# A change to a kernel

A Trainium2 kernel in raw Bass. Each change is traced through the code before it is run; then its result is given, and at the end why.

## The inputs

From the reference program:

~~~python
D_MODEL = 2048
BATCH = 1
SEQ = 512
DEPTH = 1
DEC_BATCH = 1
DEC_SEQ = 32
PAST_LEN = 512
CHUNK = 64
CONV_DIM = D_MODEL // 2
CONV_WIDTH = 31
GLA_HEADS = 4
GLA_DK = D_MODEL // 16
GLA_DV = D_MODEL // 8
GLA_RANK = 16
GLA_TAU = 16.0
QK_DIM = GLA_HEADS * GLA_DK
V_DIM = GLA_HEADS * GLA_DV
IN_COLS = 2 * CONV_DIM + 2 * QK_DIM + 2 * V_DIM + GLA_RANK
PEER_HEADS = 8
PEER_NKEYS = 128
PEER_TOPK = 16
PEER_DKEY = 256
PEER_BLOCK = 128
N_EXPERTS = PEER_NKEYS * PEER_NKEYS
LN_EPS = 1e-5
ALPHA = (2.0 * DEPTH) ** 0.25
BETA = (8.0 * DEPTH) ** -0.25
kernel_name = 'hymba_conformer_gla_peer_stream'
_drawn_inputs = setup_inputs
def setup_inputs(seed: int = 0) -> dict:
    key = jax.random.key(seed)
    ks = jax.random.split(key, 24)
    nrm = lambda i, shape, s: jax.random.normal(ks[i], shape, jnp.float32) * s
    dsc = D_MODEL ** -0.5
    w_in = jnp.concatenate([
        nrm(0, (DEPTH, D_MODEL, CONV_DIM), dsc * BETA),
        nrm(1, (DEPTH, D_MODEL, CONV_DIM), dsc),
        nrm(2, (DEPTH, D_MODEL, 2 * QK_DIM), dsc),
        nrm(3, (DEPTH, D_MODEL, V_DIM), dsc * BETA),
        nrm(4, (DEPTH, D_MODEL, V_DIM + GLA_RANK), dsc),
    ], axis=-1)
    return {
        'x_prompt': nrm(5, (BATCH, SEQ, D_MODEL), 1.0),
        'x_sample': nrm(6, (DEC_BATCH, DEC_SEQ, D_MODEL), 1.0),
        'state_conv': nrm(7, (DEPTH, DEC_BATCH, CONV_WIDTH - 1, CONV_DIM), 0.5),
        'state_gla': nrm(8, (DEPTH, DEC_BATCH, GLA_HEADS, GLA_DK, GLA_DV), 0.5),
        'w_in': w_in,
        'conv_w': nrm(9, (DEPTH, CONV_WIDTH, CONV_DIM), CONV_WIDTH ** -0.5),
        'conv_b': nrm(10, (DEPTH, CONV_DIM), 0.02),
        'conv_ln_g': 1.0 + nrm(11, (DEPTH, CONV_DIM), 0.02),
        'conv_ln_b': nrm(12, (DEPTH, CONV_DIM), 0.02),
        'gla_gate_w': nrm(13, (DEPTH, GLA_RANK, QK_DIM), GLA_RANK ** -0.5),
        'gla_gate_b': 1.0 + nrm(14, (DEPTH, QK_DIM), 0.1),
        'gla_norm_g': 1.0 + nrm(15, (DEPTH, V_DIM), 0.02),
        'w_out': nrm(16, (DEPTH, D_MODEL, D_MODEL), dsc * BETA),
        'ln1_g': 1.0 + nrm(17, (DEPTH, D_MODEL), 0.02),
        'ln1_b': nrm(18, (DEPTH, D_MODEL), 0.02),
        'peer_w_query': nrm(19, (DEPTH, D_MODEL, PEER_HEADS * PEER_DKEY), dsc),
        'peer_sub_keys': nrm(20, (DEPTH, PEER_HEADS, 2, PEER_NKEYS, PEER_DKEY // 2), (PEER_DKEY // 2) ** -0.5),
        'peer_u': nrm(21, (DEPTH, N_EXPERTS, D_MODEL), dsc),
        'peer_v': nrm(22, (DEPTH, N_EXPERTS, D_MODEL), BETA),
        'ln2_g': 1.0 + nrm(23, (DEPTH, D_MODEL), 0.02),
        'ln2_b': jax.random.normal(jax.random.fold_in(key, 99), (DEPTH, D_MODEL), jnp.float32) * 0.02,
    }
def setup_inputs(seed=0):
    import zlib
    import numpy as np
    out = dict(_drawn_inputs(seed))
    spreads = {}
    factors = {'conv_ln_g': 3.089,
     'conv_ln_b': 3.152,
     'gla_norm_g': 3.164,
     'ln2_g': 2.882,
     'ln2_b': 2.846}
    for name, (base, spread) in spreads.items():
        noise = np.random.default_rng([zlib.crc32(name.encode()), seed]).standard_normal(out[name].shape)
        drawn = base * np.exp(spread * noise) if base else spread * noise
        out[name] = __import__('jax').numpy.asarray(drawn.astype(out[name].dtype))
    for name, factor in factors.items():
        out[name] = (out[name] * factor).astype(out[name].dtype)
    return out
~~~

## The kernel

This version passes the check below. Parts that the changes do not touch are left out, as marked.

~~~python
from contextlib import ExitStack
import numpy as np
import concourse.bass as bass
from concourse import mybir
from concourse.alu_op_type import AluOpType as ALU
F32 = mybir.dt.float32
F32R = mybir.dt.float32r
BF16 = mybir.dt.bfloat16
U32 = mybir.dt.uint32
I32 = mybir.dt.int32
ACT = mybir.ActivationFunctionType
AX = mybir.AxisListType.X
P = 128
TP, TS = 512, 32
T = TP + TS
TH = T // 2
D = 2048
KT = D // P
CONV, CW = 1024, 31
CT = CONV // P
NPAD = CW - 1
EXT = NPAD + TP + NPAD + TS
YL = EXT - NPAD
HEADS, DK, DV, RANK = 4, 128, 256, 16
TAU = 16.0
CH = 64
NC = TP // CH
PH, NKEY, TOPK = 8, 128, 16
# ... lines 29 to 31 left out
GC = 32
# ... lines 33 to 65 left out
        self.before = dict(self.c.base)
# ... lines 67 to 76 left out
def program(nc, xT, w_in, w_f, w_out, w_q, u_t, v_t, conv_state, conv_w, conv_vec, gla_state,
            gate_w, gate_b, norm_g, ln_vec, sub_keys, ident_in, iota_in, masks_in,
            y_out, conv_p, conv_s, gla_p, gla_s, g_dram, h_dram, yf_dram, hf_dram):
    ctx = ExitStack()
    with ctx:
# ... lines 82 to 86 left out
        ROW = T * 4
# ... lines 88 to 93 left out
        xh = at("xh", [P, KT, T], F32R, X0)
        xl = at("xl", [P, KT, T], F32R, X1)
# ... lines 96 to 102 left out
        ident = at("ident", [P, P], F32, C0)
# ... lines 104 to 106 left out
        gb = at("gb", [P, HEADS], F32, C0 + 1632)
        ng = at("ng", [P, HEADS * 2], F32, C0 + 1664)
# ... lines 109 to 111 left out
        bcum = at("bcum", [P, T], F32, M0 + 6 * ROW)
        keep = at("keep", [P, T], F32, M0 + 7 * ROW)
        state = at("state", [P, NC + 1, DV], F32, M1)
        kdN = at("kdN", [CH, NC + 1, P], F32, M1 + 9216)
        dist0 = at("dist0", [P, T], F32, M1 + 9216 + 4608)
        qe = [at(f"qe{u}", [P, T], F32, M0 + (14 + u) * ROW) for u in range(2)]
        ke = [at(f"ke{u}", [P, T], F32, M1 + (14 + u) * ROW) for u in range(2)]
        masks = at("masks", [CH, 7, CH], F32, S0)
        gw = at("gw", [RANK, HEADS, P], F32, S0 + 1792)
        flr = at("flr", [RANK, T], F32, S0 + 3840)
        vN = at("vN", [CH, NC + 1, DV], F32, S0 + 6016)
        scT = at("scT", [CH, NC + 1, CH], F32, S0 + 15232)
        dist1 = at("dist1", [P, T], F32, S0 + 17536)
        s_new = at("s_new", [P, DV], F32, S0 + 19712)
        cwt = at("cwt", [P, CT, CW], F32, S0 + 20768)
        dist = [dist0, dist1]
        stmp = at("stmp", [CH, NC + 1, CH], F32, M1 + 9216)
# ... lines 129 to 169 left out
        OH = 2 * 4 * P * 2
        gst = [at("gst0", [P, P, GC], F32, M0 + 4 * ROW), at("gst1", [P, P, GC], F32, M1 + 4 * OH)]
        part = at("part", [P, T], BF16, M1 + 4 * OH + P * GC * 4)
# ... lines 173 to 183 left out
        ps = ctx.enter_context(nc.psum_tensor("ps", [P, 8, 512], F32))
# ... lines 185 to 188 left out
        mm = sem("tile_mm_done")
        x_hi, x_lo = sem("x_hi_split"), sem("x_lo_split")
        f_mm, f_out, z_out, ones_set = sem("f_mm"), sem("f_out"), sem("z_out"), sem("ones_set")
        dve, act = sem("dve_step"), sem("act_step")
        gz_mm, soft, gz_ra, gz_rd = sem("gate_mm"), sem("softplus"), sem("gate_read_act"), sem("gate_read_dve")
        vt_mm, vt_out, kt_mm, kt_out = sem("v_turned"), sem("v_out"), sem("k_turned"), sem("k_out")
        dist_s, decay_s, qke, sc_mm, sc_out = (
            sem("distances"), sem("decays"), sem("qk_decayed"), sem("score_mm"), sem("score_out"))
        qb_s, kd_s, p_mm, p_out, o_mm, o_out, rs_mm, head_out = (
# ... lines 198 to 201 left out
        sg_s, glu_s, yf_s, csq_s, csq_u, yf_st, cst_s, cmean_mm, stat_s, ycn_s, ysilu_s, mixh_s, mix_s, mixc_s = (
            sem("gate_sigmoid"), sem("glu_done"), sem("conv_done"), sem("conv_square"),
# ... lines 204 to 207 left out
        tap_s, hf_st, hf_in = sem("conv_tap"), sem("head_stored"), sem("heads_back")
# ... lines 209 to 213 left out
        inv_s, root_s = sem("inverse_variance"), sem("inverse_deviation")
# ... lines 215 to 226 left out
        NZ, NCV, NO, NQ = 6 * HEADS, 2 * CT, KT, 2 * PH
        A_OUT, A_Q, A_U = NZ + NCV, NZ + NCV + NO, NZ + NCV + NO + NQ
        BLK = 10
        assert BLK * HEADS == A_OUT and 2 * HEADS == CT
# ... lines 231 to 234 left out
        e_state, e_sample = NPAD + TP, NPAD + TP + NPAD
        def n_conv(c):
            return BLK * (c // 2) + 2 * (c % 2)
        def n_head(h, j):
            return BLK * h + 4 + j
        chunks = [(c, c * CH, CH) for c in range(NC)] + [(NC, TP, TS)]
        def parts(a):
            return a.rearrange("p (h t) -> p h t", h=2)
        def zr(u):
            return ps[:, 2 * u:2 * u + 2, 0:TH]
# ... lines 245 to 250 left out
        def _(sp):
# ... lines 252 to 263 left out
            for dst, src in ((ident, ident_in), (iota, iota_in), (cvec, conv_vec), (gb, gate_b), (ng, norm_g),
# ... lines 265 to 272 left out
            stream(w_in, 2, 1, (NZ + NCV) // 2)
# ... lines 274 to 278 left out
            sp.wait_ge(mm, A_Q)
# ... lines 280 to 315 left out
        def _(pool):
            nc.gpsimd.memset(ones[:], 1.0).then_inc(ones_set, 1)
            def lo(n, u, freed):
                pool.wait_ge(whi, n + 1)
                if freed is not None:
                    pool.wait_ge(mm, freed)
# ... lines 322 to 333 left out
            for k in range(KT):
                pool.wait_ge(x2h_s, k + 1)
                nc.gpsimd.tensor_tensor(xl[:, k], x2t[k % 4][:], f(xh[:, k]), ALU.subtract).then_inc(x2_s, 1)
# ... lines 337 to 340 left out
            pool.wait_ge(root_s, HEADS + 3)
# ... lines 342 to 346 left out
        def _(pe):
            mat = nc.tensor.matmul
            def job(u, n, ah, al, out, waits, first_k=None, ks=range(KT), begin=True, end=True):
                if begin:
                    pe.wait_ge(wlo, n + 1)
                    for s, v in waits:
                        pe.wait_ge(s, v)
                for k in ks:
                    if first_k:
                        first_k(k)
                    for w, m in ((wh, ah), (wh, al), (wl, ah)):
                        for h in range(2):
                            ins = mat(out[:, h], w[:, u, k], m[:, k, halves[h]],
                                      start=(begin and k == ks[0] and w is wh and m is ah),
                                      stop=(end and k == ks[-1] and w is wl))
                if end:
                    ins.then_inc(mm, 1)
            pe.sem_inc(g_mm, AHEAD)
            pe.wait_ge(wf_in, 16)
            for k in range(KT):
                if k % 4 == 0:
                    pe.wait_ge(x_in[k // 4], 16)
                for h in range(2):
                    ins = mat(ps[0:RANK, 4 + h, 0:TH], wf_raw[:, k], x_raw[:, k, halves[h]],
                              start=(k == 0), stop=(k == KT - 1))
            ins.then_inc(f_mm, 1)
            def mean_mm(s1, s2, b, wait, value, done):
                pe.wait_ge(wait, value)
                for j, s in enumerate((s1, s2)):
                    for i in range(2):
                        ins = mat(ps[:, b + 2 * j + i, 0:TH], ones[:], s[:, halves[i]], start=True, stop=True)
                ins.then_inc(done, 1)
            def conv_waits(c, gate):
                if c % 2:
                    return [(sg_s if gate else glu_s, c)]
                return [(z_out, 3 * c if gate else 3 * c - 1)] if c else []
            def conv_piece(h, i):
                if h + 1 == HEADS:
                    return
# ... lines 386 to 422 stand in the diff
                        if c == NC and l == 0:
                            continue
                        bank, col = (b, c * CH) if c < NC else (b + 1, 0)
# ... lines 426 to 451 stand in the diff
                    for c, t0, n in chunks:
                        o_ps = ps[:, 4 + v, t0:t0 + n] if c < NC else ps[:, 6, v * TS:(v + 1) * TS]
                        vs_ = slice(v * P, (v + 1) * P)
                        ins = mat(o_ps, vN[0:n, c, vs_], scT[0:n, c, 0:n], start=True, stop=(c == 0))
# ... lines 456 to 480 stand in the diff
                    pe.wait_ge(mix_s, 1 + (k >= 12))
                else:
                    pe.wait_ge(mixc_s, k + 1)
            for u in range(2):
                job(u, A_OUT + u, mh, ml, zr(u), [(stat_s, 1)], w_out_k, ks=range(CT, KT), end=False)
            for k in range(CT):
                for u in range(2):
                    job(u, A_OUT + u, mh, ml, zr(u), [], w_out_k, ks=range(k, k + 1), begin=False, end=(k == CT - 1))
            with pe.Fori(1, NO // 2) as i:
                for u in range(2):
                    job(u, i * 2 + (A_OUT + u), mh, ml, zr(u), [(r_s, i * 2 + (u - 1))])
            mean_mm(sum1, sum2, 4, rst_s, 1, rmean_mm)
            def x2_k(k):
                pe.wait_ge(x2_s, k + 1)
            def q_job(u, n):
                job(u, n + A_Q, xh, xl, zr(u), [(q_out, n - 1)])
            def key_scores(u, n):
                pe.wait_ge(q_out, n + 1)
                if not (isinstance(n, int) and n < 2):
                    pe.wait_ge(s_out, n - 1)
                for tt in range(TT):
                    m = P if tt < 4 else TS
                    o_ps = ps[0:m, 4 + 2 * u, tt * P:tt * P + P] if tt < 4 else ps[0:m, 5 + 2 * u, 0:P]
                    key = skT[:, n] if isinstance(n, int) else skT[:, bass.ds(n, 1)].rearrange("p o c -> p (o c)")
                    ins = mat(o_ps, qT[:, u, tt * P:tt * P + m], key, start=True, stop=True)
                ins.then_inc(s_mm, 1)
            for k in range(KT):
                for u in range(2):
                    job(u, A_Q + u, xh, xl, zr(u), [(r_s, NO)], x2_k, ks=range(k, k + 1), begin=(k == 0),
                        end=(k == KT - 1))
# ... lines 511 to 518 left out
            def u_tile(n, u):
                job(u, n + A_U, xh, xl, zr(u), [(h_out, n + 1)])
# ... lines 521 to 534 left out
            for a in range(3):
                for tt in range(TT):
                    m = P if tt < 4 else TS
                    src = picks[0:m, a, tt].rearrange("p h k -> p (h k)")
                    col = a * 4 * P + tt * P
                    dst = ps[:, 4 + a, tt * P:tt * P + m] if tt < 4 else ps[:, 7, a * TS:a * TS + m]
                    ins = nc.tensor.transpose(dst, src, ident[0:m, 0:m])
# ... lines 542 to 557 left out
            def v_tile(g, v, i, u):
                pe.wait_ge(wlo, (g * EG + (A_V + u + 1)) + i * 2)
                pe.wait_ge(w_s, g * EG + EG)
                for d in range(2):
# ... lines 562 to 564 left out
                    ins.then_inc(mm, 1)
# ... lines 566 to 572 left out
            for e in range(EG):
                pe.wait_ge(w_s, e + 1)
                for d in range(2):
                    ins = v_products(0, 0, d, e)
                    if e == EG - 1:
                        ins.then_inc(mm, 1)
# ... lines 579 to 586 left out
        def _(a):
            C = Counts(a)
            go = nc.scalar.activation
            def hi(n, u, freed):
                a.wait_ge(w_in_s[u], n * 8 + (16 - 8 * u))
                if freed is not None:
                    a.wait_ge(mm, freed)
                go(wh[:, u], wraw[:, u], ACT.Copy).then_inc(whi, 1)
# ... lines 595 to 597 left out
            for i in range(4):
                a.wait_ge(x_in[i], 16)
                go(xh[:, 4 * i:4 * i + 4], x_raw[:, 4 * i:4 * i + 4], ACT.Copy).then_inc(x_hi, 1)
            hi(0, 0, None)
            hi(1, 1, None)
            a.wait_ge(f_mm, 1)
            go(parts(flr[:]), ps[0:RANK, 4:6, 0:TH], ACT.Copy).then_inc(f_out, 1)
            a.wait_ge(consts_in, 16 * 9)
            def root(buf, n):
                a.wait_ge(inv_s, n + 1)
                go(buf[:], buf[:], ACT.Sqrt).then_inc(root_s, 1)
            def gla_state_in(h):
                a.dma_start(state[:, 0], gla_state[:, h]).then_inc(gs_in, 16)
            gla_state_in(0)
            a.wait_ge(x_lo, 4)
            a.dma_start(cst[:], conv_state).then_inc(cst_in, 16)
            def conv_value(c):
                n = n_conv(c)
                a.wait_ge(mm, n + 1)
                hi(n + 2, 0, None)
            def conv_gate(c):
                n, e = n_conv(c) + 1, c % 2
                a.wait_ge(mm, n + 1)
                if c >= 2:
                    a.wait_ge(yf_s, c - 1)
                go(ext[:, e, NPAD:NPAD + TH], ps[:, 2, 0:TH], ACT.Sigmoid)
                go(ext[:, e, NPAD + TH:e_state], ps[:, 3, 0:TP - TH], ACT.Sigmoid)
                go(ext[:, e, e_sample:EXT], ps[:, 3, TP - TH:TH], ACT.Sigmoid).then_inc(sg_s, 1)
                hi(n + 2, 1, None)
            def conv_square(c):
                a.wait_ge(yf_s, c + 1)
                a.dma_start(yf_dram[c], yfb[:, c % 2]).then_inc(yf_st, 16)
                if c:
                    a.wait_ge(csq_u, c)
                go(csq[:], yfb[:, c % 2], ACT.Square).then_inc(csq_s, 1)
# ... lines 633 to 670 stand in the diff
                if h + 1 < HEADS:
                    gla_state_in(h + 1)
                for v in range(2):
                    go(z[:, 2 + v, 0:TP], ps[:, 4 + v, :], ACT.Copy)
                    go(ke[v][:, 0:TP], ps[:, 4 + v, :], ACT.Square)
                go(z[:, 2:4, TP:T], ps[:, 6, 0:2 * TS].rearrange("p (v t) -> p v t", v=2), ACT.Copy)
                for v in range(2):
                    ins = go(ke[v][:, TP:T], ps[:, 6, v * TS:(v + 1) * TS], ACT.Square)
                ins.then_inc(o_out, 1)
                if not nxt:
                    root(csum2, h)
                    a.wait_ge(yf_st, 16 * CT)
                    a.dma_start(hf[:, 0:CT - 2], hf_dram).then_inc(hf_in, 16)
                    a.wait_ge(st_out, 32 * HEADS)
# ... lines 685 to 708 stand in the diff
            a.wait_ge(stat_s, 1)
            for i in range(2):
                a.wait_ge(hf_in, 16)
                go(mh[:, CT + 4 * i:CT + 4 * i + 4], hf[:, 4 * i:4 * i + 4], ACT.Copy).then_inc(mixh_s, 1)
            for c in range(CT + 1):
                if c < CT:
                    a.wait_ge(ycn_s, c + 1)
                    go(yf[:, c], yf[:, c], ACT.Silu, scale=cvec[:, 1, c:c + 1],
                       bias=cvec[:, 2, c:c + 1]).then_inc(ysilu_s, 1)
                if c:
                    a.wait_ge(ysilu_s, c)
                    go(mh[:, c - 1], yf[:, c - 1], ACT.Copy).then_inc(mixh_s, 1)
            with C.loop(NO // 2, {}) as i:
                for u in range(2):
                    n = i * 2 + u
                    a.wait_ge(mm, n + (A_OUT + 1))
                    hi(n + (A_OUT + 2), u, None)
                    a.wait_ge(r_s, n + 1)
                    a.wait_ge(rsq_u, n + 1)
                    go(sq[:], r1[:, bass.ds(n, 1)].rearrange("p o t -> p (o t)"), ACT.Square).then_inc(rsq_s, 1)
            root(sum2, HEADS + 1)
            for k in range(KT + 1):
                if k < KT:
                    a.wait_ge(x2n_s, k + 1)
                    go(x2t[k % 4][:], x2t[k % 4][:], ACT.Identity, scale=lvec[:, 0, k:k + 1],
                       bias=lvec[:, 1, k:k + 1]).then_inc(x2a_s, 1)
                if k:
                    a.wait_ge(x2a_s, k)
                    go(xh[:, k - 1], x2t[(k - 1) % 4][:], ACT.Copy).then_inc(x2h_s, 1)
            a.wait_ge(sc_set, 1)
            def q_evict(u, n, hi_next):
                a.wait_ge(mm, n + (A_Q + 1))
                if not (isinstance(n, int) and n < 2):
                    a.wait_ge(s_mm, n - 1)
                go(parts(qT[:, u]), zr(u), ACT.Copy).then_inc(q_out, 1)
                if hi_next:
                    hi(n + (A_Q + 2), u, None)
            def score_evict(n, slot, first=False):
# ... lines 747 to 749 left out
                go(sc[:, slot, 0:4].rearrange("p q k -> p (q k)"), ps[:, 4 + 2 * (slot % 2), :], ACT.Copy)
                go(sc[0:TS, slot, 4], ps[0:TS, 5 + 2 * (slot % 2), 0:P], ACT.Copy).then_inc(s_out, 1)
# ... lines 752 to 760 left out
            def u_tile(n, w, first):
                a.wait_ge(mm, n + (A_U + 1))
                if w % 2 == 0 and not first:
                    a.wait_ge(h_st[w // 2], (n - w) * 4)
                C.done(go(parts(hb[:, w // 2, w % 2]), zr(w % 2), ACT.Gelu), h_out)
                hi(n + (A_U + 2), w % 2, None)
# ... lines 767 to 779 left out
            go(picks[:, 0], picks[:, 0], ACT.Exp).then_inc(ge_s, 1)
            u_four(U_A - 1)
            a.wait_ge(pt_mm, 1)
            for j in range(3):
                go(picksT[:, j, 0:TP], ps[:, 4 + j, :], ACT.Copy)
            go(picksT[:, :, TP:T], ps[:, 7, 0:3 * TS].rearrange("p (a t) -> p a t", a=3), ACT.Copy).then_inc(pt_out, 1)
            def g_evict(c, b, q, stored):
# ... lines 787 to 789 left out
                C.done(go(gst[b][:, :, 4 * q:4 * q + 4].rearrange("p i t -> p t i"),
                          ps[:, 4 + q % 4, :].rearrange("p (t i) -> p t i", t=4), ACT.Copy), g_out)
# ... lines 792 to 808 left out
            for e in range(EG):
                a.wait_ge(wp_s, e + 1)
                go(Wh[0][:, e], wt[e % 2][:], ACT.Copy).then_inc(wh_s, 1)
            with a.Fori(0, (NG - 1) * EG // 2) as i:
                for u in range(2):
                    hi(i * 2 + (A_V + u + 2), u, i * 4 + (A_V + 2 * u + 2))
            for m in range(EG):
                n = (NG - 1) * EG + m
                if m + 2 < EG:
                    hi(A_V + n + 2, m % 2, A_V + 2 * n + 2)
# ... lines 819 to 823 left out
            root(fsum2, HEADS + 2)
            for k in range(KT):
# ... lines 826 to 829 left out
                go(acc[:, k], acc[:, k], ACT.Identity, scale=lvec[:, 2, k:k + 1],
                   bias=lvec[:, 3, k:k + 1]).then_inc(n2_out, 1)
            a.wait_ge(y_st, 16 * (KT // 2))
            a.wait_ge(st_out, 32 * HEADS)
# ... lines 834 to 839 left out
        def _(v_):
# ... lines 841 to 849 left out
            for i in range(4):
                s = slice(4 * i, 4 * i + 4)
                v_.wait_ge(x_hi, i + 1)
                C.inc(tt_(xl[:, s], x_raw[:, s], f(xh[:, s]), ALU.subtract), x_lo)
# ... lines 854 to 856 left out
            nc.vector.memset(keep[:, 0:TP:CH], 0.0)
            nc.vector.memset(keep[:, TP:TP + 1], 0.0)
            C.done(nc.vector.memset(scT[:], 0.0), dve)
            v_.wait_ge(consts_in, 16 * 9)
            def blocks(ap, l):
                m = LEVELS[l]
                n = (TP if m == CH // 2 else T) // (2 * m)
                return ap[:, 0:n * 2 * m].rearrange("p (n two m) -> p n two m", two=2, m=m), n, m
            def gla(h):
                q, k, c1 = z[:, 0], z[:, 1], 2 * h + 1
                v_.wait_ge(gz_ra, h + 1)
                C.done(ts_(parts(bcum[:]), yr(0), gb[:, h:h + 1], 0.0, ALU.add, ALU.min), gz_rd)
                conv_add_square(c1 - 1)
                conv_rows(c1)
                conv_taps(c1, 0, 4)
                v_.wait_ge(soft, h + 1)
                C.done(tt_(ke[0][:], bcum[:], qe[0][:], ALU.subtract), dve)
                C.done(nc.vector.tensor_tensor_scan(bcum[:], keep[:], ke[0][:], 0.0, ALU.mult, ALU.add), dve)
                def distances(l):
                    b, n, m = blocks(bcum, l)
                    d, _, _ = blocks(dist[l % 2], l)
                    mid = b[:, :, 0, m - 1:m].to_broadcast([P, n, m])
                    tt_(d[:, :, 0], mid, b[:, :, 0], ALU.subtract)
                    C.done(tt_(d[:, :, 1], b[:, :, 1], mid, ALU.subtract), dist_s)
                def take_scores(l):
                    v_.wait_ge(sc_mm, 7 * h + l + 1)
                    b = 4 + 2 * (l % 2)
                    m8 = masks[:, l:l + 1].to_broadcast([CH, NC, CH])
                    src = ps[0:CH, b, :].rearrange("p (c t) -> p c t", c=NC)
                    if l == 0:
                        C.done(tt_(scT[:, 0:NC], src, m8, ALU.mult), sc_out)
                        return
                    tt_(stmp[:, 0:NC], src, m8, ALU.mult)
                    dst = scT if l == 1 else stmp
                    C.done(tt_(dst[0:TS, NC, 0:TS], ps[0:TS, b + 1, 0:TS], masks[0:TS, l, 0:TS], ALU.mult), sc_out)
                    ins = tt_(scT[:, 0:NC], scT[:, 0:NC], stmp[:, 0:NC], ALU.add)
                    if l > 1:
                        ins = tt_(scT[0:TS, NC, 0:TS], scT[0:TS, NC, 0:TS], stmp[0:TS, NC, 0:TS], ALU.add)
                    C.done(ins, dve)
                distances(0)
                conv_taps(c1, 4, 6)
                v_.wait_ge(z_out, 6 * h + 2)
                for l in range(6):
                    if l < 5:
                        distances(l + 1)
                    conv_taps(c1, 6 + 2 * l, 8 + 2 * l)
                    v_.wait_ge(decay_s, 8 * h + l + 1)
                    if l >= 2:
                        take_scores(l - 2)
                    n = TP if l == 0 else T
                    tt_(qe[l % 2][:, 0:n], q[:, 0:n], dist[l % 2][:, 0:n], ALU.mult)
                    C.done(tt_(ke[l % 2][:, 0:n], k[:, 0:n], dist[l % 2][:, 0:n], ALU.mult), qke)
                end = bcum[:, 0:TP].rearrange("p (c t) -> p c t", c=NC)
                tt_(dist[0][:, 0:TP].rearrange("p (c t) -> p c t", c=NC),
                    end[:, :, CH - 1:CH].to_broadcast([P, NC, CH]), end, ALU.subtract)
                C.done(tt_(dist[0][:, TP:T], bcum[:, T - 1:T].to_broadcast([P, TS]), bcum[:, TP:T], ALU.subtract),
# ... lines 913 to 920 stand in the diff
                C.done(tt_(qe[1][:], q, qe[0][:], ALU.mult), qb_s)
                conv_taps(c1, 22, 24)
                take_scores(6)
                v_.wait_ge(decay_s, 8 * h + 8)
                C.done(tt_(ke[0][:], k, dist[0][:], ALU.mult), kd_s)
                conv_taps(c1, 24, CW)
                conv_end(c1)
                v_.wait_ge(p_mm, 2 * h + 1)
                v_.wait_ge(st_out, 32 * h)
                C.done(cp(state[:, 1], ps[:, 4, 0:DV]), dve)
                for c in range(1, NC):
                    e = c * CH + CH - 1
                    C.done(stt_(state[:, c + 1], state[:, c], qe[0][:, e:e + 1],
                                ps[:, 4 + c // 2, (c % 2) * DV:(c % 2 + 1) * DV], ALU.mult, ALU.add),
                           p_out if c == NC - 1 else dve)
                v_.wait_ge(gs_in, 16 * (h + 1))
                v_.wait_ge(p_mm, 2 * h + 2)
                C.done(stt_(s_new[:], state[:, 0], qe[0][:, T - 1:T], ps[:, 4, 0:DV], ALU.mult, ALU.add), p_out)
                conv_add_square(c1)
                if h == HEADS - 1:
# ... lines 941 to 946 stand in the diff
                v_.wait_ge(root_s, C.base[inv_s.name])
                for v in range(2):
                    C.done(stt_(z[:, 2 + v], z[:, 2 + v], ng[:, 2 * h + v:2 * h + v + 1], qe[0][:],
                                ALU.mult, ALU.mult), dve)
                v_.wait_ge(z_out, 6 * h + 6)
                for v in range(2):
                    j = 2 * h + v
                    to = hf[:, j] if h == HEADS - 1 else z[:, 2 + v]
                    C.done(tt_(to, z[:, 2 + v], z[:, 4 + v], ALU.mult), head_out if v else dve)
            def glu(c):
                e = c % 2
                v_.wait_ge(mm, n_conv(c) + 1)
                v_.wait_ge(sg_s, c + 1)
                for r, src in ((slice(NPAD, NPAD + TH), ps[:, 0, 0:TH]),
                               (slice(NPAD + TH, e_state), ps[:, 1, 0:TP - TH])):
                    tt_(ext[:, e, r], src, ext[:, e, r], ALU.mult)
                r = slice(e_sample, EXT)
                C.done(tt_(ext[:, e, r], ps[:, 1, TP - TH:TH], ext[:, e, r], ALU.mult), glu_s)
            def conv_rows(c):
                e = c % 2
                C.done(cp(ext[:, e, e_state:e_sample], cst[:, c]), dve)
                cp(cpo[:, 0, c], ext[:, e, TP:TP + NPAD])
                C.done(cp(cpo[:, 1, c], ext[:, e, EXT - NPAD:EXT]), dve)
            def conv_taps(c, w0, w1):
                for w in range(w0, w1):
                    y_, rows, tap = yb[w % 2], ext[:, c % 2, w:w + YL], cwt[:, c, w:w + 1]
                    if w == 0:
                        ins = ts_(y_[:], rows, tap, cvec[:, 0, c:c + 1], ALU.mult, ALU.add)
                    elif w == 1:
                        ins = ts_(y_[:], rows, tap, None, ALU.mult)
                    else:
                        ins = stt_(y_[:], rows, tap, y_[:], ALU.mult, ALU.add)
                    C.lag(ins, tap_s)
            def conv_end(c):
                e = c % 2
                if c and c % 2 == 0:
                    v_.wait_ge(yf_st, 16 * c)
                v_.wait_ge(tap_s, C.value(tap_s))
                tt_(yfb[:, e, 0:TP], yb[0][:, 0:TP], yb[1][:, 0:TP], ALU.add)
                C.done(tt_(yfb[:, e, TP:T], yb[0][:, e_state:YL], yb[1][:, e_state:YL], ALU.add), yf_s)
                C.done(tt_(csum1[:], csum1[:], yfb[:, e], ALU.add), dve)
            def conv_add_square(c):
                v_.wait_ge(csq_s, c + 1)
                C.done(tt_(csum2[:], csum2[:], csq[:], ALU.add), csq_u)
            def norm_stats(n, s1, s2, t, sums):
                C.done(ts_(parts(s1[:]), sums(0), 1.0 / n, None, ALU.mult), dve)
                C.done(tt_(t[:], s1[:], s1[:], ALU.mult), dve)
                C.done(stt_(parts(s2[:]), sums(1), 1.0 / n, parts(t[:]), ALU.mult, ALU.subtract), dve)
                C.done(ts_(s2[:], s2[:], 0.0, EPS, ALU.max, ALU.add), dve)
                C.done(nc.vector.reciprocal(s2[:], s2[:]), inv_s)
                v_.wait_ge(root_s, C.base[inv_s.name])
            v_.wait_ge(cst_in, 16)
            for e in range(2):
                nc.vector.memset(ext[:, e, 0:NPAD], 0.0)
            nc.vector.memset(csum1[:], 0.0)
# ... lines 1002 to 1010 stand in the diff
            C.done(cp(sum2[:], csum2[:]), stat_s)
            for i in range(2):
                r = slice(CT + 4 * i, CT + 4 * i + 4)
                v_.wait_ge(mixh_s, i + 1)
                C.inc(tt_(ml[:, r], hf[:, 4 * i:4 * i + 4], f(mh[:, r]), ALU.subtract), mix_s)
            for c in range(0, CT, 2):
                v_.wait_ge(yf_in[c // (CT // 2)], 16)
                for d in range(2):
                    C.lag(tt_(yf[:, c + d], yf[:, c + d], sum1[:], ALU.subtract), dve)
                v_.wait_ge(dve, C.value(dve))
                for d in range(2):
                    C.inc(tt_(yf[:, c + d], yf[:, c + d], sum2[:], ALU.mult), ycn_s)
            v_.wait_ge(ycn_s, CT)
            v_.wait_ge(mix_s, 2)
            nc.vector.memset(sum1[:], 0.0)
            C.done(nc.vector.memset(sum2[:], 0.0), dve)
            with C.loop(NO // 2, {dve: 4, r_s: 2, rsq_u: 2}) as i:
                for u in range(2):
                    n = bass.ds(i * 2 + u, 1)
                    v_.wait_ge(mm, i * 2 + (A_OUT + u + 1))
                    C.done(stt_(parts(one(r1[:, n])), parts(one(f(xh[:, n]))), ALPHA, zr(u), ALU.mult, ALU.add), dve)
                    C.done(stt_(one(r1[:, n]), one(f(xl[:, n])), ALPHA, one(r1[:, n]), ALU.mult, ALU.add), r_s)
                    C.done(tt_(sum1[:], sum1[:], one(r1[:, n]), ALU.add), dve)
                    v_.wait_ge(rsq_s, i * 2 + (u + 1))
                    C.done(tt_(sum2[:], sum2[:], sq[:], ALU.add), rsq_u)
            v_.sem_inc(rst_s, 1)
            C.done(nc.vector.memset(sc[:], 0.0), sc_set)
# ... lines 1038 to 1091 left out
            for a in range(2):
                C.done(cp(part[:], picksT[:, 0]), dve)
                C.done(cp(gate_p[a][:], part[:]), dve)
# ... lines 1095 to 1107 left out
            with C.loop(KT, {dve: 2}) as k:
                kk = bass.ds(k, 1)
                C.done(ts_(one(acc[:, kk]), one(f(xh[:, kk])), ALPHA, None, ALU.mult), dve)
                C.done(stt_(one(acc[:, kk]), one(f(xl[:, kk])), ALPHA, one(acc[:, kk]), ALU.mult, ALU.add), dve)
# ... lines 1112 to 1125 left out
            def add_y(g, i, u):
                for d in range(2):
                    v_.wait_ge(mm, (g * KT + (A_V + 2 * u + d + 1)) + i * 4)
                    dd = bass.ds(i * 4 + (2 * u + d), 1)
                    a_ = parts(one(acc[:, dd]))
                    C.done(tt_(a_, a_, yr(d), ALU.add), y_add)
            v_.wait_ge(mm, A_V)
# ... lines 1133 to 1160 left out
            for k in range(KT):
                v_.wait_ge(mm, A_V + (NG - 1) * KT + k + 1)
                a_ = parts(acc[:, k])
# ... lines 1164 to 1179 left out
def _level_masks():
    s, t = np.arange(CH)[:, None], np.arange(CH)[None, :]
    m = [((s // l) % 2 == 0) & (t // l == s // l + 1) for l in LEVELS] + [s == t]
    return np.ascontiguousarray(np.stack(m, 1).astype(np.float32))
def kernel(x_prompt, x_sample, state_conv, state_gla, w_in, conv_w, conv_b, conv_ln_g, conv_ln_b,
# ... lines 1185 to 1189 left out
    QK, V = HEADS * DK, HEADS * DV
    o = np.cumsum([0, CONV, CONV, QK, QK, V, V])
    part = {n: _tiles(w_in[:, o[i]:o[i + 1]], P) for i, n in enumerate(["val", "gate", "q", "k", "v", "g"])}
    order = []
    for h in range(HEADS):
        for c in (2 * h, 2 * h + 1):
            order += [part["val"][c], part["gate"][c]]
        order += [part["q"][h], part["k"][h], part["v"][2 * h], part["v"][2 * h + 1],
                  part["g"][2 * h], part["g"][2 * h + 1]]
# ... lines 1199 to 1201 left out
    ins = {
# ... lines 1203 to 1210 left out
        "conv_w": np.ascontiguousarray(np.asarray(conv_w)[0].T.reshape(CT, P, CW).transpose(1, 0, 2)),
        "conv_vec": np.ascontiguousarray(np.stack([vec(conv_b), vec(conv_ln_g), vec(conv_ln_b)], 1)),
        "gla_state": np.ascontiguousarray(np.asarray(state_gla)[0, 0].transpose(1, 0, 2)),
        "gate_w": np.ascontiguousarray(np.asarray(gla_gate_w)[0].reshape(RANK, HEADS, P)),
# ... lines 1215 to 1219 left out
        "ident": np.eye(P, dtype=np.float32),
# ... lines 1221 to 1223 left out
    outs = {"y": (P, KT, T), "conv_p": (P, CT, NPAD), "conv_s": (P, CT, NPAD),
            "gla_p": (P, HEADS, DV), "gla_s": (P, HEADS, DV)}
# ... lines 1226 to 1239 left out
    return (np.ascontiguousarray(y[None, :TP]), np.ascontiguousarray(y[None, TP:]),
            rows(r["out_conv_p"]), states(r["out_gla_p"]), rows(r["out_conv_s"]), states(r["out_gla_s"]))
~~~

## The check

Each version is built for the chip and then run in the instruction-level simulator with its race detector on. The run must end, and the outputs must be finite and agree with the reference within bounds. A version can fail by a data race, a semaphore race, a deadlock, NaN or inf, wrong values, a read of memory that it has not written, or a refusal by the build. The simulator fills memory that was never written with NaN and refuses most reads of bytes that still belong to an earlier tile.

## Change 1, to the kernel above

~~~diff
--- before.py
+++ after.py
@@ -386,37 +386,31 @@
                 c, gate, q = 2 * h + 2 + i // 8, i // 4 % 2, i % 4
                 job(gate, n_conv(c) + gate, xh, xl, zr(gate), conv_waits(c, gate),
                     ks=range(4 * q, 4 * q + 4), begin=(q == 0), end=(q == 3))
+            def head_job(h, j, **part):
+                w = [(z_out, 6 * h + j - 1)] if j >= 2 else [((glu_s, sg_s)[j], 2 * h + 2)]
+                job(j % 2, n_head(h, j), xh, xl, zr(j % 2), w, **part)
+            def vg_pieces(h, i):
+                j, q = 2 + i // 2, i % 2
+                head_job(h, j, ks=range(8 * q, 8 * q + 8), begin=(q == 0), end=(q == 1))
             def gla(h):
                 q, k = z[:, 0], z[:, 1]
                 pe.wait_ge(f_out, 1)
                 pe.wait_ge(consts_in, 16 * 9)
+                if h:
+                    pe.wait_ge(inv_s, h)
                 for i in range(2):
                     ins = mat(ps[:, 4 + i, 0:TH], gw[:, h], flr[:, halves[i]], start=True, stop=True)
                 ins.then_inc(gz_mm, 1)
-                conv_piece(h, 0)
-                pe.wait_ge(gz_ra, h + 1)
-                pe.wait_ge(gz_rd, h + 1)
-                pe.wait_ge(z_out, 6 * (h + 1))
-                for c in range(NC):
-                    for v in range(2):
-                        col = (c % 2) * DV + v * P
-                        ins = nc.tensor.transpose(ps[0:CH, 4 + c // 2, col:col + P],
-                                                  z[:, 2 + v, c * CH:(c + 1) * CH], ident[:])
-                ins.then_inc(vt_mm, 1)
-                conv_piece(h, 1)
-                pe.wait_ge(vt_out, 2 * h + 1)
-                for v in range(2):
-                    ins = nc.tensor.transpose(ps[0:TS, 4, v * P:v * P + P], z[:, 2 + v, TP:T], ident[:])
-                ins.then_inc(vt_mm, 1)
-                conv_piece(h, 2)
-                conv_piece(h, 3)
+                head_job(h, 1)
+                vg_pieces(h, 0)
                 for l in range(7):
                     b = 4 + 2 * (l % 2)
                     a, m = (ke[l % 2], qe[l % 2]) if l < 6 else (z[:, 1], z[:, 0])
                     if l < 6:
                         pe.wait_ge(qke, 6 * h + l + 1)
                     if l == 0:
-                        pe.wait_ge(vt_out, 2 * h + 2)
+                        pe.wait_ge(gz_ra, h + 1)
+                        pe.wait_ge(gz_rd, h + 1)
                     if l >= 2:
                         pe.wait_ge(sc_out, 7 * h + l - 1)
                     for c, t0, n in chunks:
@@ -426,26 +420,38 @@
                         ins = mat(ps[0:n, bank, col:col + n], a[:, t0:t0 + n], m[:, t0:t0 + n],
                                   start=True, stop=True)
                     ins.then_inc(sc_mm, 1)
-                    if l < 4:
-                        conv_piece(h, 4 + l)
-                conv_piece(h, 8)
-                conv_piece(h, 9)
+                    vg_pieces(h, l + 1)
+                pe.wait_ge(z_out, 6 * h + 4)
+                pe.wait_ge(sc_out, 7 * h + 7)
+                for c in range(NC):
+                    for v in range(2):
+                        col = (c % 2) * DV + v * P
+                        ins = nc.tensor.transpose(ps[0:CH, 4 + c // 2, col:col + P],
+                                                  z[:, 2 + v, c * CH:(c + 1) * CH], ident[:])
+                ins.then_inc(vt_mm, 1)
+                conv_piece(h, 0)
+                pe.wait_ge(vt_out, 2 * h + 1)
+                for v in range(2):
+                    ins = nc.tensor.transpose(ps[0:TS, 4, v * P:v * P + P], z[:, 2 + v, TP:T], ident[:])
+                ins.then_inc(vt_mm, 1)
+                conv_piece(h, 1)
                 pe.wait_ge(kd_s, h + 1)
-                pe.wait_ge(sc_out, 7 * h + 7)
+                pe.wait_ge(vt_out, 2 * h + 2)
                 for c, t0, n in chunks:
                     ins = nc.tensor.transpose(ps[0:n, 4 + c // 4, (c % 4) * P:(c % 4) * P + P],
                                               ke[0][:, t0:t0 + n], ident[:])
                 ins.then_inc(kt_mm, 1)
-                conv_piece(h, 10)
+                conv_piece(h, 2)
                 pe.wait_ge(kt_out, h + 1)
                 for c in range(NC):
                     ins = mat(ps[:, 4 + c // 2, (c % 2) * DV:(c % 2 + 1) * DV], kdN[:, c], vN[:, c],
                               start=True, stop=True)
                 ins.then_inc(p_mm, 1)
-                conv_piece(h, 11)
+                conv_piece(h, 3)
                 pe.wait_ge(p_out, 2 * h + 1)
                 mat(ps[:, 4, 0:DV], kdN[0:TS, NC], vN[0:TS, NC], start=True, stop=True).then_inc(p_mm, 1)
-                conv_piece(h, 12)
+                conv_piece(h, 4)
+                conv_piece(h, 5)
                 pe.wait_ge(qb_s, h + 1)
                 pe.wait_ge(p_out, 2 * h + 2)
                 for v in range(2):
@@ -456,25 +462,25 @@
                         if c:
                             ins = mat(o_ps, state[:, c % NC, vs_], qe[1][:, t0:t0 + n], start=False, stop=True)
                 ins.then_inc(o_mm, 1)
+                conv_piece(h, 6)
+                conv_piece(h, 7)
                 if h == HEADS - 1:
+                    pe.wait_ge(z_out, NZ)
                     mean_mm(csum1, csum2, 0, cst_s, 1, cmean_mm)
-                conv_piece(h, 13)
                 pe.wait_ge(o_out, h + 1)
                 for i in range(2):
                     for v in range(2):
                         ins = mat(ps[:, 4 + i, 0:TH], ones[:], ke[v][:, halves[i]], start=(v == 0), stop=(v == 1))
                 ins.then_inc(rs_mm, 1)
-                conv_piece(h, 14)
-                conv_piece(h, 15)
+                for i in range(8, 16):
+                    conv_piece(h, i)
             pe.wait_ge(x_lo, 4)
             pe.wait_ge(ones_set, 1)
             for c in range(2):
                 for gate in range(2):
                     job(gate, n_conv(c) + gate, xh, xl, zr(gate), conv_waits(c, gate))
             for h in range(HEADS):
-                for j in range(6):
-                    w = [(z_out, 6 * h + j - 1)] if j >= 2 else [((glu_s, sg_s)[j], 2 * h + 2)]
-                    job(j % 2, n_head(h, j), xh, xl, zr(j % 2), w)
+                head_job(h, 0)
                 gla(h)
             def w_out_k(k):
                 if k >= CT:
@@ -633,38 +639,60 @@
             for c in range(2):
                 conv_value(c)
                 conv_gate(c)
+            def evict(h, j):
+                n = n_head(h, j)
+                a.wait_ge(mm, n + 1)
+                if h:
+                    a.wait_ge(head_out, h)
+                if h and j == 2:
+                    a.wait_ge(hf_st, 16 * h)
+                go(parts(z[:, j]), zr(j % 2), ACT.Silu if j >= 4 else ACT.Copy,
+                   scale=DK ** -0.5 if j == 0 else 1.0).then_inc(z_out, 1)
+                hi(n + 2, j % 2, n + 1)
+            def decay(h, l):
+                a.wait_ge(dist_s, 7 * h + l + 1)
+                n = TP if l == 0 else T
+                go(dist[l % 2][:, 0:n], dist[l % 2][:, 0:n], ACT.Exp, scale=1.0 / TAU).then_inc(decay_s, 1)
             def gla(h):
                 nxt = 2 * h + 2 if h + 1 < HEADS else None
+                if h:
+                    a.wait_ge(head_out, h)
+                    a.dma_start(hf_dram[:, 2 * h - 2:2 * h], z[:, 2:4]).then_inc(hf_st, 16)
+                evict(h, 0)
                 a.wait_ge(gz_mm, h + 1)
                 C.done(go(parts(qe[0][:]), yr(0), ACT.Abs, bias=gb[:, h:h + 1]), gz_ra)
                 C.done(go(qe[0][:], qe[0][:], ACT.Exp, scale=-1.0), act)
                 go(qe[0][:], qe[0][:], ACT.Ln, bias=1.0).then_inc(soft, 1)
+                conv_square(2 * h)
+                decay(h, 0)
+                decay(h, 1)
+                evict(h, 1)
+                decay(h, 2)
+                evict(h, 2)
+                decay(h, 3)
+                decay(h, 4)
+                evict(h, 3)
+                decay(h, 5)
+                a.wait_ge(sc_mm, 7 * h + 5)
+                go(qe[0][:], bcum[:], ACT.Exp, scale=1.0 / TAU).then_inc(decay_s, 1)
+                evict(h, 4)
+                a.wait_ge(dist_s, 7 * h + 7)
+                go(dist[0][:], dist[0][:], ACT.Exp, scale=1.0 / TAU).then_inc(decay_s, 1)
+                evict(h, 5)
                 a.wait_ge(vt_mm, 2 * h + 1)
                 go(vN[:, 0:NC].rearrange("p (b c) v -> p b (c v)", c=2), ps[0:CH, 4:8, :], ACT.Copy).then_inc(vt_out, 1)
                 a.wait_ge(vt_mm, 2 * h + 2)
                 go(vN[0:TS, NC], ps[0:TS, 4, 0:DV], ACT.Copy).then_inc(vt_out, 1)
-                if nxt:
-                    conv_value(nxt)
-                for l in range(6):
-                    a.wait_ge(dist_s, 7 * h + l + 1)
-                    n = TP if l == 0 else T
-                    go(dist[l % 2][:, 0:n], dist[l % 2][:, 0:n], ACT.Exp, scale=1.0 / TAU).then_inc(decay_s, 1)
-                if nxt:
-                    conv_gate(nxt)
-                a.wait_ge(sc_mm, 7 * h + 5)
-                go(qe[0][:], bcum[:], ACT.Exp, scale=1.0 / TAU).then_inc(decay_s, 1)
-                a.wait_ge(dist_s, 7 * h + 7)
-                go(dist[0][:], dist[0][:], ACT.Exp, scale=1.0 / TAU).then_inc(decay_s, 1)
                 a.wait_ge(kt_mm, h + 1)
                 go(kdN[:, 0:NC].rearrange("p (b c) v -> p b (c v)", c=4), ps[0:CH, 4:6, :], ACT.Copy)
                 go(kdN[0:TS, NC], ps[0:TS, 6, 0:P], ACT.Copy).then_inc(kt_out, 1)
+                if nxt:
+                    conv_value(nxt)
                 a.wait_ge(p_out, 2 * h + 2)
                 a.dma_start(gla_p[:, h], state[:, NC]).then_inc(st_out, 16)
                 a.dma_start(gla_s[:, h], s_new[:]).then_inc(st_out, 16)
                 conv_square(2 * h + 1)
-                if nxt:
-                    conv_value(nxt + 1)
-                else:
+                if not nxt:
                     a.dma_start(conv_p, cpo[:, 0]).then_inc(cst_out, 16)
                     a.dma_start(conv_s, cpo[:, 1]).then_inc(cst_out, 16)
                 a.wait_ge(o_mm, h + 1)
@@ -685,24 +713,13 @@
                     for i in range(2):
                         r = slice(i * CT // 2, (i + 1) * CT // 2)
                         a.dma_start(yf[:, r], yf_dram[r].rearrange("c p t -> p c t")).then_inc(yf_in[i], 16)
+                else:
+                    conv_gate(nxt)
                 root(qe[0], h if nxt else h + 1)
                 if nxt:
+                    conv_value(nxt + 1)
                     conv_gate(nxt + 1)
             for h in range(HEADS):
-                for j in range(6):
-                    n = n_head(h, j)
-                    a.wait_ge(mm, n + 1)
-                    if h:
-                        a.wait_ge(head_out, h)
-                        if j == 0:
-                            a.dma_start(hf_dram[:, 2 * h - 2:2 * h], z[:, 2:4]).then_inc(hf_st, 16)
-                        if j == 2:
-                            a.wait_ge(hf_st, 16 * h)
-                    go(parts(z[:, j]), zr(j % 2), ACT.Silu if j >= 4 else ACT.Copy,
-                       scale=DK ** -0.5 if j == 0 else 1.0).then_inc(z_out, 1)
-                    hi(n + 2, j % 2, n + 1)
-                    if j == 3:
-                        conv_square(2 * h)
                 gla(h)
             a.wait_ge(head_out, HEADS)
             a.wait_ge(cst_out, 32)
@@ -913,8 +930,6 @@
                        dist_s)
                 conv_taps(c1, 18, 20)
                 take_scores(4)
-                if h + 1 < HEADS:
-                    glu(2 * h + 2)
                 conv_taps(c1, 20, 22)
                 take_scores(5)
                 v_.wait_ge(decay_s, 8 * h + 7)
@@ -941,6 +956,8 @@
                     v_.sem_inc(cst_s, 1)
                     v_.wait_ge(cmean_mm, 1)
                     norm_stats(CONV, csum1, csum2, csq, zr)
+                else:
+                    glu(c1 + 1)
                 v_.wait_ge(rs_mm, h + 1)
                 C.done(ts_(parts(qe[0][:]), yr(0), 1.0 / DV, EPS, ALU.mult, ALU.add), dve)
                 C.done(nc.vector.reciprocal(qe[0][:], qe[0][:]), inv_s)
@@ -1002,9 +1019,10 @@
             C.done(nc.vector.memset(csum2[:], 0.0), dve)
             glu(0)
             for h in range(HEADS):
+                conv_rows(2 * h)
+                conv_taps(2 * h, 0, CW // 2)
                 glu(2 * h + 1)
-                conv_rows(2 * h)
-                conv_taps(2 * h, 0, CW)
+                conv_taps(2 * h, CW // 2, CW)
                 conv_end(2 * h)
                 gla(h)
             cp(sum1[:], csum1[:])
~~~

### Trace

1. The hunks in order.
- PE `gla`: adds `head_job` and `vg_pieces`. Jobs j=2..5 are cut into halves of 8 k and interleaved with the gate and score matmuls. `inv_s >= h` guards the gate matmul. The v transposes move after the scores, and conv pieces 0..15 move later.
- PE main loop: only `head_job(h, 0)` precedes `gla(h)`.
- PE tail of `gla`: `z_out >= NZ` is added before `mean_mm` on banks 0..3.
- ACT: adds `evict` and `decay`, and reorders `conv_value`, `conv_gate` and `conv_square(2h)`.
- DVE: `glu(2h+2)` moves after `conv_add_square(c1)`, and `glu(2h+1)` moves into the middle of the taps of 2h.

2. PE job order and weight slots. Is `mm` order unchanged? Per h the order is j=0, j=1, then `vg_pieces(h,0..7)` = j 2,2,3,3,4,4,5,5, since pieces 0..7 come from the first call plus l+1 for l=0..6. Conv pieces 0..15 follow: value and gate of 2h+2, then of 2h+3. The order equals `n_head` = BLK·h+4+j, then `n_conv(2h+2)` = BLK(h+1). `mm` increments in order of n, and `job` uses `wlo >= n+1`. This holds.

3. ACT `hi` order. `evict` j calls `hi(n+2, j%2, n+1)` for j=0..5, then `conv_value(2h+2)`, `conv_gate`, `conv_value`, `conv_gate`. So `whi` rises in order of n. `conv_value` calls `hi(n+2,0,None)` after `mm >= n+1`. For h=3, `evict` j=4,5 prepares A_OUT and A_OUT+1. The order is kept.

4. PSUM banks 0..3 before each job.
- j=0 waits `glu_s >= 2h+2`, and j=1 waits `sg_s >= 2h+2`.
- j=2 waits `z_out >= 6h+1`, the eviction of j=0 from banks 0-1; j=3 waits 6h+2; j=4 waits 6h+3; j=5 waits 6h+4.
- `conv_waits(2h+2, 0)` waits `z_out >= 3c-1 = 6h+5`, which is j=4 evicted. The gate waits 6h+6. c=2h+3 waits `glu_s >= c` and `sg_s >= c`.

These match the bank users.

5. Banks 4,5 at the gate matmul. Its last reader is DVE's `ts_(qe[0], yr(0))` for the RMS at h-1, followed by `reciprocal ... inv_s`. The guard is `inv_s >= h`. Within the heads, `norm_stats` also increments `inv_s` only at h=3, after the third RMS. So `inv_s >= h` for h ≤ 3 means RMS h-1 is done. Banks 4-7 then pass to the scores, guarded by `gz_ra`, `gz_rd`. Banks 6,7 are first used at l=1; bank 6's last reader is the ACT Square before `o_out`, which PE awaited. Bank 7 was last read before `p_out`. Closed by these lines.

6. v transposes write banks 4..7 after `sc_out >= 7h+7`. All score reads in `take_scores` 0..6 come before that. `take_scores(l)` reads b+1 in the instruction carrying `sc_out`, and the earlier `stmp` read is an older DVE instruction on the same FIFO. `z_out >= 6h+4` covers z[:,2], z[:,3]. After `vt_out 2h+2` the k transposes write banks 4..6, with `kd_s` covering ke[0]. kt is evicted with `kt_out`, then p_mm writes 4..7. All closed.

7. z reuse. `evict(h,0)` needs the old z[:,0] reads finished: `head_out >= h`, which trails all of head h-1 on DVE. PE's l=6 scores of z[:,0:2] precede `sc_mm`, which DVE consumed. z[:,2:4] is overwritten at j=2 after `hf_st >= 16h`. Writes of z[:,4] and z[:,5] wait `head_out`. DVE's q·dist reads wait `z_out >= 6h+2`, and its gate multiply waits 6h+6.

8. Is anything in DVE's stream able to deadlock? ACT for head h runs: `evict(h,0)`, gate Abs/Exp/Ln, `conv_square(2h)`, `decay` 0, 1, `evict(h,1)`, ...
- `evict(h,0)` needs mm of j=0, which needs `glu_s >= 2h+2`, i.e. `glu(2h+1)`. DVE: `conv_rows(2h)`, 15 taps, `glu(2h+1)` needing `sg_s >= 2h+2`. ACT did `conv_gate(2h+1)` before. Fine. `conv_gate(nxt+1)` waits `yf_s >= nxt`: `conv_end(2h+1)` gives yf_s = 2h+2 = nxt, done earlier in `gla(h)`.
- `conv_gate(nxt)` waits `yf_s >= 2h+1`, done.
- `conv_square(2h)` waits `yf_s >= 2h+1` from `conv_end(2h)`, before DVE's `gla(h)`, and for c>0 `csq_u >= 2h`, from `conv_add_square(2h-1)` in the previous head. DVE's `conv_add_square(c1-1)` comes after the `gz_ra` wait; ACT's square follows Ln with no wait on DVE. Fine.

9. ACT `decay(h,1)` precedes `evict(h,1)`. DVE: `distances(0)`, then `z_out >= 6h+2` (j=1 evicted), and only then the loop's `distances(1)`. ACT `decay(h,1)` waits `dist_s >= 7h+2`, which comes from `distances(1)`, inside the loop at l=0 after `v_.wait_ge(z_out, 6 * h + 2)`. That z_out count needs `evict(h,1)`, which sits behind `decay(h,1)` in ACT's FIFO. Is there another source of either count?
 - `z_out` is incremented only in `evict`. With h=0 it stands at 1 after `evict(0,0)`.
 - `dist_s` is incremented by `distances(l)` and by the end-of-chunk subtraction, which comes after the loop. It stands at 1 after `distances(0)`.

10. By hand for h=0. DVE: `gz_rd`, `conv_add_square(0)`, `conv_rows(1)`, taps 0..3, `soft >= 1`, ke subtract, scan, `distances(0)` (dist_s=1), taps 4..5, then the wait for z_out >= 2. ACT: z_out=1, Abs, Exp, Ln (soft=1), `conv_square(0)`, `decay(0,0)` (needs dist_s >= 1, met), `decay(0,1)` needs dist_s >= 2. ACT stops there. PE can finish job j=1 and start j=2 on z_out >= 1, but it increments neither semaphore. Then it waits `qke >= 1`, which DVE gives only inside the loop. ACT waits for DVE and DVE waits for ACT. The cycle is closed on every schedule, as the Trainium skill says ScalarE and VectorE queues are strict FIFO.

11. Was the old order free of this? There all six evictions of head h preceded ACT's `gla(h)`, so `z_out` was already 6h+6 when DVE reached its wait of 6h+2. The added order puts `decay(h, 1)` in front of `evict(h, 1)`, while the DVE wait keeps its place. That accounts for the passing version.

12. Remaining places, briefly.
- `qe[0]` Exp on `decay_s` waits `sc_mm >= 7h+5`, so PE's reads of qe[0] for l=4 are done.
- `glu(c1+1)` after `conv_add_square(c1)` needs `sg_s >= 2h+3` from `conv_gate(nxt)`, which sits before `root(qe[0])` on ACT and after `o_out`; `rs_mm` is waited for after it, and PE reaches `rs_mm` from `o_out` after pieces 0..7, whose c=2h+2 jobs need only `z_out`. No second cycle shows.
- `mean_mm` at h=3 on banks 0..3 is guarded by `z_out >= NZ` = 24.
- The halves of `glu(2h+1)` touch the other ext slot from the taps of 2h.

13. Weighing. The bank and z orders are closed by printed waits. The one fault is the cycle between `v_.wait_ge(z_out, 6 * h + 2)` on VectorE and `decay(h, 1)` ahead of `evict(h, 1)` on ScalarE. It is met in the first head, before any output of that head, and does not depend on timing. The forecast is a deadlock at h=0.

Verdict before the run: it deadlocks (chance of passing: 3 in 100).

### Result

The version deadlocked.

~~~text
DeadlockException: Deadlock detected!
simulate(): machine quiescent with 11 timeline(s) still parked — deadlock:
  Core 0: DVE waits for ACT, ACT waits for DVE.
  The program has branches, so an instruction said to be still to come may never run.
  Core 0: DVE is stuck at I-10284 (TensorTensor, kernel.py:896): z_out (Sem116) is 1 and must be >= 2. ACT I-8746 (Activation, kernel.py:649) would add 1, but comes 1 instruction after I-8744, where ACT is stuck; 22 more instructions would add to it.
  Core 0: ACT is stuck at I-8744 (Activation, kernel.py:655): distances (Sem128) is 1 and must be >= 2. DVE I-10285 (TensorTensor, kernel.py:897) would add 1, but comes 1 instruction after I-10284, where DVE is stuck; 26 more instructions would add to it.
  Core 0: PE is stuck at I-1269 (EventSemaphore, just before kernel.py:420): qk_decayed (Sem130) is 0 and must be >= 1. DVE I-10293 (TensorTensor, kernel.py:925) would add 1, but comes 6 instructions after I-10284, where DVE is stuck; 23 more instructions 
~~~

## Trying a fix

Steps 9 and 10 found this. DVE is stuck with `z_out` 1 of 2, ACT with `distances` 1 of 2, and PE merely follows at `qk_decayed` 0 of 1. A repair must evict j=1 before `decay(h, 1)`; swapping those two ACT calls supplies it and keeps the interleaving.

~~~diff
--- before.py
+++ after.py
@@ -666,6 +666,6 @@
                 conv_square(2 * h)
                 decay(h, 0)
+                evict(h, 1)
                 decay(h, 1)
-                evict(h, 1)
                 decay(h, 2)
                 evict(h, 2)
~~~

`evict(h, 1)` needs only `mm` from `head_job(h, 1)`, which waits for `sg_s` and follows the gate matmul, so `z_out` reaches 6h+2 and DVE goes on to `distances(1)`. Traced onward, `evict(h, 2)` needs the l=0 scores, `evict(h, 3)` those of l=2, `evict(h, 4)` those of l=4, and each has its decays by then. The rest of the reordering has never run, so a hidden race or a wait in a left-out line remains the risk. Chance of passing: 88 in 100.

The patched version passed the check.

The pass confirms that swapping the two calls ends the deadlock; the patched version was not run on a chip. The patch cures the fault and gives up no overlap, since `distances(1)` already followed `evict(h, 1)` through `z_out`. "A repair must evict" is too strong: `distances` reads no `z`, so the DVE wait could move instead. "needs only `mm`" is false: past head 0 `evict` also waits for `head_out`, already met in `evict(h, 0)`.

## Why change 1 failed

The rule is in-order issue: the Trainium skill calls the ScalarE and VectorE queues strict FIFO and lists unsatisfiable semaphore waits as a cause of hangs. Two such queues stop for good when each waits for an increment queued behind the other's wait. Before the change all six evictions of a head came ahead of ACT's `gla(h)`, which protected the early DVE wait. A chip would hang too (not run).

The trace in hindsight. The forecast before the first run was right, and steps 9 and 10 decided it.

Step 8 is false where it says "ACT's square follows Ln with no wait on DVE". `conv_square` waits `yf_s >= 2h + 1` and, past c = 0, `csq_u >= 2h`, both raised by DVE. They are met because `conv_end(2h)` runs before DVE's `gla(h)` and `conv_add_square(2h - 1)` runs in the previous head.

Two smaller statements are too broad. Step 6 says that `take_scores(l)` reads bank b+1 in the instruction carrying `sc_out`; at l = 0 that instruction reads bank b, and b+1 is not read. Step 12 says that the jobs of c = 2h+2 need only `z_out`; `job` also waits for `wlo`, whose `hi` steps ACT issues in `evict(h, 4)` and `evict(h, 5)`. Neither bears on the deadlock.

The closings of banks, `z` and later waits in steps 4 to 7 and 12 lie mostly beyond the stall, so the failing run did not test them. The patched version ran through those lines and passed, and no second fault showed.

To carry over. When steps are reordered on one in-order engine, list for each wait what it needs from the other engines, and check that no wait which those engines must pass first needs an increment now queued behind it, directly or through a third engine.
